# A transformer layer with recurrent mixing, attention and product-key experts

A Trainium2 kernel in Tile, and a series of changes to it. Each change is traced through the code, then its result is given.

Phase 1 normalises the input, runs a two-direction recurrent mixer and a softmax attention, and merges both through gated projections into `x1T`. `mm3` takes each fp32 operand as a high and a low part and adds three products in PSUM; `wload` streams the weights through small rotating tiles. Phase 2 normalises again, scores product keys, picks experts, then runs a dense pass over 128 weight chunks for blocks 0 to 2 and row gathers for block 3. `ple` adds a gated per-layer term half by half, normalises and stores the output. Tracked data dependencies and the slots of each tile tag order all engines.

## The inputs

The reference program's inputs, by name, type and shape:

~~~text
x: float32 [1, 512, 1024]
p: float32 [1, 1, 512, 256]
positions: int32 [1, 512]
g_mix: float32 [1, 1024]
w_in: float32 [1, 1024, 4384]
rw_mu: float32 [1, 1920]
rw_w0: float32 [1, 2, 512]
rw_w2: float32 [1, 2, 64, 512]
rw_a0: float32 [1, 2, 512]
rw_a2: float32 [1, 2, 64, 512]
rw_g2: float32 [1, 128, 512]
rw_k_k: float32 [1, 512]
rw_k_a: float32 [1, 512]
rw_r_k: float32 [1, 512]
rw_gn_w: float32 [1, 512]
rw_gn_b: float32 [1, 512]
mla_g_qa: float32 [1, 256]
mla_w_qup: float32 [1, 256, 768]
mla_g_kva: float32 [1, 128]
mla_w_kvup: float32 [1, 128, 1024]
w_br_rwkv: float32 [1, 512, 1024]
w_br_mla: float32 [1, 512, 1024]
w_out: float32 [1, 1024, 1024]
g_ffn: float32 [1, 1024]
peer_w_q: float32 [1, 1024, 2048]
peer_sub_keys: float32 [1, 8, 2, 128, 128]
peer_u: float32 [1, 16384, 1024]
peer_v: float32 [1, 16384, 1024]
g_ple: float32 [1, 1024]
w_ple_gate: float32 [1, 1024, 1024]
w_ple_proj: float32 [1, 256, 1024]
g_final: float32 [1024]
~~~

## The kernel

This version passes the check below. Parts that the changes do not touch are left out, as marked.

~~~python
import itertools
import math
import numpy as np
import concourse.bass as bass
import concourse.tile as tile
from concourse import mybir
import concourse._compat as _compat
def _quiet(msg, *args, **kwargs):
    pass
_compat.warn_once_per_call_stack = _quiet
_compat.log.warn_once_per_call_stack = _quiet
F32 = mybir.dt.float32
F32R = mybir.dt.float32r
F16 = mybir.dt.float16
I32 = mybir.dt.int32
U32 = mybir.dt.uint32
AF = mybir.ActivationFunctionType
OP = mybir.AluOpType
AX = mybir.AxisListType
PSUM = bass.MemoryType.PSUM
DRAM = bass.MemoryType.DRAM
T, D = 512, 1024
NEXP = 16384
C0 = math.exp(-0.5)
_VEC = [("g_mix", 8), ("mu", 15), ("w0", 8), ("a0", 8), ("k_k", 4), ("k_a", 4), ("r_k", 4),
# ... lines 26 to 30 left out
NVEC = _o
def host_layout(x, p, positions, g_mix, w_in, rw_mu, rw_w0, rw_w2, rw_a0, rw_a2, rw_g2,
# ... lines 33 to 36 left out
    A = {}
# ... lines 38 to 47 left out
    vec = {"g_mix": cols(g_mix[0]), "mu": cols(rw_mu[0]), "w0": cols(rw_w0[0].reshape(-1)),
# ... lines 49 to 51 left out
           "inv": np.tile(inv, 8)[:, None]}
# ... lines 53 to 72 left out
    A["w_pg"] = c(w_ple_gate[0].reshape(4, 2, 128, 2, 512).transpose(3, 0, 2, 1, 4).reshape(8, 128, 1024))
    A["w_pp"] = c(w_ple_proj[0].reshape(2, 128, 1024))
    A["g_ple"] = c(g_ple)
    A["g_fin"] = c(g_final.reshape(1, 1024))
# ... lines 77 to 79 left out
def drive(main, fill):
    for need in main:
        while need > 0:
            got = next(fill, None)
            if got is None:
                break
            need -= got
def phase1(nc, tc, A, dbg):
    s = K()
    pool = tc.alloc_tile_pool
    s.const = const = pool(name="const", bufs=1)
    s.W = W = pool(name="w", bufs=2)
    s.WX, s.E, s.nw = None, 0, 0
    vec = const.tile([128, NVEC], F32, name="vec")
    nc.sync.dma_start(vec, A["vecs"])
    s.V = V = lambda n, i: vec[:, VOFF[n] + i:VOFF[n] + i + 1]
    def wload(src, pl=None, row=False):
        raw = (pl if pl is s.E else s.W).tile([128, 8, 128], F32, name="wraw", bufs=RAWB if pl is s.E else 3)
        nc.sync.dma_start(raw, src)
        s.nw += 1
        pl = pl or (s.WX if s.WX and s.nw % 3 == 0 else s.W)
        hi = pl.tile([128, 8, 128], F32R, name="whi", **(dict(tag="row", bufs=ROWS) if row else {}))
        lo = pl.tile([128, 8, 128], F32R, name="wlo", **(dict(tag="row", bufs=ROWS) if row else {}))
        nc.scalar.activation(hi, raw, AF.Copy)
        nc.vector.tensor_sub(lo, raw, hi.bitcast(F32))
        return hi, lo
    s.wload = wload
    def mm3(out, hi, lo, xh, xl, ks):
        n = len(ks)
        for i, (kw, kx) in enumerate(ks):
            nc.tensor.matmul(out, hi[:, kw], xh[:, kx], start=(i == 0), stop=False)
            nc.tensor.matmul(out, hi[:, kw], xl[:, kx], start=False, stop=False)
            nc.tensor.matmul(out, lo[:, kw], xh[:, kx], start=False, stop=(i == n - 1))
    s.mm3 = mm3
    def split(hi, lo, src):
        nc.scalar.activation(hi, src, AF.Copy)
        nc.vector.tensor_sub(lo, src, hi.bitcast(F32))
    s.split = split
    ones = const.tile([128, 128], F32, name="ones")
    nc.vector.memset(ones, 1.0)
    it = const.tile([128, 128], I32, name="it")
    nc.gpsimd.iota(it, pattern=[[1, 128]], base=0, channel_multiplier=-1)
    itf = const.tile([128, 128], F32, name="itf")
    nc.vector.tensor_copy(itf, it)
    s.ident = ident = const.tile([128, 128], F32, name="ident")
    nc.vector.tensor_scalar(ident, itf, 0.0, None, op0=OP.is_equal)
    mask = const.tile([128, 2, 64], F32, name="mask")
# ... lines 127 to 130 left out
    head2 = const.tile([128, 2], F32, name="head2")
    same = const.tile([128, 128], F32, name="same")
# ... lines 133 to 138 left out
    same64 = const.tile([128, 128], F32, name="same64")
# ... lines 140 to 142 left out
    def mm_tile(shape=(128, 512), tag="mm"):
        return (ppc if tag in "cu" else pp).tile(list(shape), F32, name=tag, tag=tag, bufs=1 if tag == "u" else None)
    s.mm_tile = mm_tile
    def col_sums(ps, sq, ind, first, last):
        for tb in range(4):
            nc.tensor.matmul(ps[:, tb], sq[:, tb * 128:tb * 128 + 128], ind, start=first and tb == 0,
                             stop=last and tb == 3)
    def rsqrt(dst, src, scale, eps, pl, tag):
        sh = list(src.shape)
        m = pl.tile(sh, F32, name=tag + "m", tag=tag + "m", bufs=2)
        r = pl.tile(sh, F32, name=tag + "r", tag=tag + "r", bufs=2)
        t = pl.tile(sh, F32, name=tag + "t", tag=tag + "t", bufs=2)
        nc.vector.tensor_scalar(m, src, scale, eps, op0=OP.mult, op1=OP.add)
        nc.scalar.activation(r, m, AF.Sqrt)
        nc.vector.reciprocal(r, r)
        nc.vector.tensor_mul(t, r, r)
        nc.vector.tensor_mul(t, t, m)
        nc.vector.tensor_scalar(t, t, -0.5, 1.5, op0=OP.mult, op1=OP.add)
        nc.vector.tensor_mul(dst, r, t)
    s.rsqrt = rsqrt
    def spread(ps, r, k, pl=None, tag="spr"):
        if k > 1:
            w = pl.tile([128, 4, k, 128 // k], F32, name="spr", tag=tag)
            nc.vector.tensor_copy(w, r[:, :, :, None].to_broadcast([128, 4, k, 128 // k]))
        for tb in range(4):
            lhs = r[:, tb].to_broadcast([128, 128]) if k == 1 else w[:, tb].rearrange("p k c -> p (k c)")
            nc.tensor.matmul(ps[:, tb * 128:tb * 128 + 128], lhs, ident, start=True, stop=True)
    s.BIG = XN = pool(name="xn", bufs=1, side="right")
    xh = XN.tile([128, 8, T], F32R, name="xh")
    xl = XN.tile([128, 8, T], F32R, name="xl")
    def norm_sum(ps, x, c, pl):
        sq = pl.tile([128, T], F32, name="sq")
        nc.scalar.activation(sq, x, AF.Square)
        col_sums(ps, sq, ones[:, 0:1], c == 0, c == 7)
    def norm_split(ps, src, gname, h, l, pl, keep=None):
        r = pl.tile([128, 4, 1], F32, name="rs")
        rsqrt(r, ps, 1.0 / D, 1e-6, pl, "ns")
        pr = s.mm_tile()
        spread(pr, r, 1)
        for c in range(8):
            xn = pl.tile([128, T], F32, name="xnt")
            nc.vector.scalar_tensor_tensor(xn, src[:, c], V(gname, c), pr, op0=OP.mult, op1=OP.mult)
            split(h[:, c], l[:, c], xn)
            if keep:
                keep(c, xn)
    s.norm_split = norm_split
    X0 = pool(name="x0", bufs=2)
    xT = X0.tile([128, 8, T], F32, name="xT", bufs=1)
    for c in range(8):
        nc.sync.dma_start(xT[:, c], A["xT"][:, c])
    ps = mm_tile((128, 4, 1))
    for c in range(8):
        norm_sum(ps, xT[:, c], c, X0)
    norm_split(ps, xT, "g_mix", xh, xl, X0)
    X0.release()
    def uchunk(oc, tag="mm"):
        hi, lo = wload(A["w_in"][oc])
        ps = mm_tile(tag=tag)
        mm3(ps, hi, lo, xh, xl, [(k, k) for k in range(8)])
        return ps
    UNS = 5200
    s.gdram = gdram = pool(name="gd", bufs=1, space=DRAM)
    gates_d = gdram.tile([16, 128, T], F32, name="gates_d")
    pk_d = gdram.tile([8, 128, 4096], F32, name="pk_d")
    v_d = gdram.tile([128, 8, 8, 64], F32, name="v_d")
    x_d = gdram.tile([128, 2, 32, 32], F32, name="x_d")
    xt_d = gdram.tile([128, 32, 32], F32, name="xt_d")
    MU = pool(name="mu", bufs=2)
    cqn = MU.tile([128, 3, T], F32, name="cqn", bufs=1)
    krs = MU.tile([64, T], F32, name="krs", bufs=1)
    R = pool(name="rw", bufs=1)
    WC = R.tile([128, 2, 4, 8], F32, name="wc")
    bonus = R.tile([128, 4, T], F32, name="bonus")
    lg = R.tile([128, T], F32, name="lg")
    Oa = R.tile([128, 4, T], F32, name="Oa")
    def prep():
        P = pool(name="prep", bufs=2)
        lw = P.tile([128, T], F32, name="lw", bufs=1)
        la = P.tile([128, T], F32, name="la", bufs=1)
        omu = P.tile([128, 15], F32, name="omu", bufs=1)
        hmu = P.tile([128, 15], F32, name="hmu", bufs=1)
# ... lines 224 to 226 left out
        oka = P.tile([128, 4], F32, name="oka", bufs=1)
        nc.vector.tensor_scalar(oka, vec[:, VOFF["k_a"]:VOFF["k_a"] + 4], -1.0, 1.0, op0=OP.mult, op1=OP.add)
        w2 = P.tile([128, 512], F32, name="w2", bufs=1)
        nc.gpsimd.dma_start(w2, A["w2"])
        a2 = P.tile([128, 512], F32, name="a2", bufs=1)
        nc.gpsimd.dma_start(a2, A["a2"])
        upad = [P.tile([128, T + 2], F32, name=f"upad{i}", bufs=1) for i in range(2)]
# ... lines 234 to 237 left out
        def shifted(oc, dst):
            ps = uchunk(oc)
            u = upad[cnt[0] % 2]
            cnt[0] += 1
            nc.scalar.activation(u[:, 1:T + 1], ps, AF.Copy, scale=hmu[:, oc:oc + 1])
            t = P.tile([128, T], F32, name="sht")
            nc.vector.tensor_add(t, u[:, 0:T], u[:, 2:T + 2])
            nc.vector.scalar_tensor_tensor(dst, ps, omu[:, oc:oc + 1], t, op0=OP.mult, op1=OP.add)
        reset = P.tile([128, 8, 64], F32, name="reset", bufs=1)
# ... lines 247 to 250 left out
        B = {}
        def new(name, key, shape=(128, T), bufs=2):
            B[key] = P.tile(list(shape), F32, name=name, bufs=bufs)
            return B[key]
        def u_k(c):
            kS = new("kS", ("k", c))
            kk = new("kk", ("kk", c))
            shifted(4 + c, kS)
            nc.scalar.mul(kk, kS, V("k_k", c))
            sq = P.tile([128, T], F32, name="sht")
            nc.scalar.activation(sq, kk, AF.Square)
            B["sq", c] = sq
        def k_norm(c):
            kk = B["kk", c]
            ps = mm_tile((128, 4, 2), tag="c")
            col_sums(ps, B["sq", c], head2, True, True)
            n2 = P.tile([128, 4, 2], F32, name="n2")
            rn = P.tile([128, 4, 2], F32, name="rn")
            tn = P.tile([128, 4, 2], F32, name="tn")
            nc.vector.tensor_copy(n2, ps)
            nc.scalar.activation(rn, n2, AF.Sqrt)
            nc.vector.tensor_scalar(rn, rn, 1e-12, None, op0=OP.max)
            nc.vector.reciprocal(rn, rn)
            nc.vector.tensor_mul(tn, rn, rn)
            nc.vector.tensor_mul(tn, tn, n2)
            nc.vector.tensor_scalar(tn, tn, -0.5, 1.5, op0=OP.mult, op1=OP.add)
            nc.vector.tensor_mul(rn, rn, tn)
            nc.vector.tensor_scalar(rn, rn, 1e12, None, op0=OP.min)
            pr = mm_tile(tag="c")
            spread(pr, rn, 2, P)
            nc.vector.tensor_mul(kk, kk, pr)
        def u_r(c):
            shifted(c, new("rS", ("r", c)))
        def u_v(c):
            shifted(8 + c, new("vS", ("v", c)))
        def w_a(c, d):
# ... lines 287 to 289 left out
            sg = P.tile([128, T], F32, name="sg", bufs=1)
            nc.scalar.activation(sg, rev(ps, d), AF.Sigmoid, bias=V("w0", d * 4 + c))
            pa = mm_tile(tag="c")
            nc.tensor.matmul(pa, a2[ds_, c * 128:c * 128 + 128], la[ds_], start=True, stop=True)
            a = new("a", ("a", c, d))
            nc.scalar.activation(a, pa, AF.Sigmoid, bias=V("a0", d * 4 + c))
            L = P.tile([128, T], F32, name="L", bufs=1)
            nc.vector.tensor_tensor_scan(L, reset.rearrange("p c t -> p (c t)"), sg, 0.0, op0=OP.mult, op1=OP.add)
            E = new("E", ("E", c, d), (128, 8, 65))
# ... lines 299 to 303 left out
        def abkr(c, d):
            bi, ki = (0, 1) if d == 0 else (1, 0)
            BK = new("bk", ("bk", c, d), (128, 8, 2, 64))
            AR = new("ar", ("ar", c, d), (128, 8, 2, 64))
# ... lines 308 to 310 left out
            nb = P.tile([128, T], F32, name="nb", bufs=1)
# ... lines 312 to 314 left out
            kd = P.tile([128, T], F32, name="kd", bufs=1)
# ... lines 316 to 325 left out
        def gram(c, d):
            AR = B["ar", c, d]
            BKf = B["bk", c, d].rearrange("p c a t -> p c (a t)")
            for q in range(2):
                sl = slice(q * 64, q * 64 + 64)
                gm = P.tile([128, 8, 128], F32, name="gm")
# ... lines 332 to 342 left out
        def bkt_(c, d):
            BKf = B["bk", c, d].rearrange("p c a t -> p c (a t)")
            bkt = P.tile([128, 8, 128], F32, name="bkt", bufs=1)
            for half in range(2):
                pt = mm_tile((128, 4, 128), tag="c")
                for i in range(4):
                    nc.tensor.transpose(pt[:, i], BKf[:, half * 4 + i], ident)
                nc.scalar.activation(bkt[:, half * 4:half * 4 + 4], pt, AF.Copy)
            o = 2048 + (d * 4 + c) * 128
            nc.gpsimd.dma_start(pk_d[:, :, o:o + 128].rearrange("k s t -> s k t"), bkt)
        def v_t(c):
            vS = B["v", c]
            vRS = P.tile([128, 8, 2, 64], F32, name="vRS", bufs=1)
            nc.vector.tensor_copy(vRS[:, :, 0], vS[:, ::-1].rearrange("p (c t) -> p c t", t=64))
            nc.gpsimd.tensor_copy(vRS[:, :, 1], vS.rearrange("p (c t) -> p c t", t=64))
            vtok = P.tile([128, 8, 128], F32, name="vtok", bufs=1)
# ... lines 359 to 365 left out
            t = P.tile([128, T], F32, name="sht")
# ... lines 367 to 402 left out
    def inverse():
        UX = CH.tile([128, 2, 2, 32, 32], F32, name="UX", bufs=1)
        U, X = UX[:, 0], UX[:, 1]
        tmp = CH.tile([128, 2, 256], F32, name="xtmp", tag="sw", bufs=1)
# ... lines 407 to 421 left out
        XTt = CH.tile([128, 32, 32], F32, name="XTt", tag="yv")
# ... lines 423 to 425 left out
    def others():
# ... lines 427 to 432 left out
        for i in range(3):
            sq = MU.tile([128, T], F32, name="gt")
            nc.scalar.activation(sq, cqn[:, i], AF.Square, scale=1.0 / 16 if i < 2 else 1.0 / math.sqrt(128.0))
            col_sums(pss[:, i // 2], sq, ones[:, 0:1], i == 0, i == 2)
        rs = MU.tile([128, 2, 4, 1], F32, name="rs")
# ... lines 438 to 447 left out
    def gates(i0, i1):
        for i in range(i0, i1):
            ps = uchunk(19 + i, "s")
            gt = MU.tile([128, T], F32, name="gt")
            nc.scalar.activation(gt, ps, AF.Sigmoid)
            nc.sync.dma_start(gates_d[i], gt)
            yield UNS
    YM = pool(name="ym", bufs=1, side="right")
    ymla = YM.tile([128, 4, T], F32, name="ymla")
# ... lines 457 to 460 left out
    CH = pool(name="ch", bufs=2)
    M = pool(name="mla", bufs=2, side="right")
    def chain():
        xtv = xt_d.rearrange("(d h c) r k -> d h c r k", d=2, h=8)
        xv = x_d.rearrange("(d h c) b r k -> d c b r h k", d=2, h=8)
        XS = [CH.tile([128, 8, 64], F32, name=f"Xs{i}", bufs=1) for i in range(2)]
        for x in XS:
            nc.gpsimd.memset(x, 0.0)
        S = CH.tile([128, 8, 64], F32, name="S")
        nc.vector.memset(S, 0.0)
        wc = CH.tile([128, 4, 2, 8], F32, name="wcd", bufs=1)
# ... lines 472 to 475 left out
        L = {}
        def load(cc):
            pk = s.BIG.tile([128, 4096], F32, name="pk", tag="xh" if cc % 2 == 0 else "xl")
            nc.gpsimd.dma_start(pk, pk_d[cc])
            yv = CH.tile([128, 2, 8, 64], F32, name="yv")
            nc.gpsimd.dma_start(yv[64:128, 0], v_d[64:128, cc])
            nc.gpsimd.dma_start(yv[0:64, 1], v_d[0:64, cc])
            Xt = CH.tile([128, 8, 32], F32, name="Xt")
# ... lines 484 to 491 left out
        def pre1(cc):
# ... lines 493 to 498 left out
            ax = CH.tile([128, 8, 32], F32, name="ax")
# ... lines 500 to 505 left out
            zv = CH.tile([128, 8, 64], F32, name="zv")
            nc.scalar.activation(zv, pzv, AF.Copy)
            L[cc] += (ax, zv)
        def pre2(cc):
            ax = L[cc][5]
            px = mm_tile((128, 8, 32), tag="c")
            Xs = XS[cc % 2]
            for h in range(8):
                for o in (0, 64):
                    nc.tensor.matmul(px[o:o + 32, h], ax[o + 32:o + 64, h], Xs[o + 32:o + 64, h, 32:64],
                                     start=True, stop=True)
            for o in (0, 64):
                nc.vector.tensor_copy(Xs[o:o + 32, :, 32:64], px[o:o + 32])
# ... lines 519 to 525 left out
        for cc in range(8):
# ... lines 527 to 529 left out
            else:
# ... lines 531 to 534 left out
                z = CH.tile([128, 8, 64], F32, name="z")
# ... lines 536 to 543 left out
            if cc < 7:
                sw = CH.tile([128, 8, 64], F32, name="sw", bufs=1)
# ... lines 546 to 548 left out
            if cc < 7:
# ... lines 550 to 555 left out
                Sn = CH.tile([128, 8, 64], F32, name="S")
# ... lines 557 to 578 left out
            if cc < 7:
                S = Sn
        if dbg:
            nc.sync.dma_start(dbg["oa"], Oa)
        g2 = CH.tile([128, 512], F32, name="g2", tag="sw", bufs=1)
        nc.gpsimd.dma_start(g2, A["g2"])
        yield 2000
        for c in range(4):
# ... lines 587 to 589 left out
            sq = CH.tile([128, T], F32, name="gsq", tag="zv")
# ... lines 591 to 595 left out
            for c in (c - 1, c):
                ps = mm_tile((128, 4, 2), tag="c")
                col_sums(ps, L["sq", c], head2, True, True)
                rstd = CH.tile([128, 4, 2], F32, name="rstd")
# ... lines 600 to 612 left out
    def attn():
        wkv = M.tile([128, 2, 512], F32, name="wkv", bufs=1)
        nc.sync.dma_start(wkv, A["wkv"])
        posi = M.tile([128, T], I32, name="posi", tag="qh")
        nc.sync.dma_start(posi, A["pos"].to_broadcast([128, T]))
        ang = M.tile([128, T], F32, name="ang", tag="kh")
        nc.vector.tensor_copy(ang, posi)
        nc.vector.tensor_scalar(ang, ang, V("inv", 0), None, op0=OP.mult)
        nn = M.tile([128, T], F32, name="nn", tag="rt", bufs=1)
# ... lines 622 to 629 left out
        cosT = M.tile([128, T], F32, name="cosT", bufs=1)
        sinT = M.tile([128, T], F32, name="sinT", bufs=1)
# ... lines 632 to 635 left out
        sgn = M.tile([128, 1], F32, name="sgn", bufs=1)
        pid = M.tile([128, 1], I32, name="pid", bufs=1)
# ... lines 638 to 642 left out
        krt = M.tile([128, T], F32, name="krt", bufs=1)
        kr2 = M.tile([128, T], F32, name="kr2", tag="rt", bufs=1)
# ... lines 645 to 647 left out
        vt = M.tile([128, 4, 512], F32, name="vt", bufs=1)
# ... lines 649 to 653 left out
        YT = {}
        sc_ = 96.0 ** -0.5
        QK, EU = {}, {}
        def proj(h):
            wq = M.tile([128, 2, 128], F32, name="wq")
# ... lines 659 to 662 left out
            qh = M.tile([128, T], F32, name="qh")
            kh = M.tile([128, T], F32, name="kh")
            rt = M.tile([128, T], F32, name="rt", bufs=1)
# ... lines 666 to 674 left out
        def score(n):
            h, qb = divmod(n, 4)
            qh, kh = QK[h]
            ps = mm_tile(tag="s")
            nc.tensor.matmul(ps, qh[0:96, qb * 128:qb * 128 + 128], kh[0:96], start=True, stop=True)
            mx = M.tile([128, 4], F32, name="mx", bufs=6)
            nc.vector.tensor_reduce(mx[:, 0:1], ps, axis=AX.X, op=OP.max)
            nc.vector.tensor_scalar(mx[:, 1:2], mx[:, 0:1], -sc_, None, op0=OP.mult)
            e = M.tile([128, T], F32, name="e", bufs=EB)
            nc.scalar.activation(e, ps, AF.Exp, scale=sc_, bias=mx[:, 1:2], accum_out=mx[:, 2:3])
            nc.vector.reciprocal(mx[:, 3:4], mx[:, 2:3])
            EU[n] = e, mx
        def trans(n):
            e, mx = EU[n]
            pt = mm_tile((128, 4, 128), tag="mm")
            for kb in range(4):
                nc.tensor.transpose(pt[:, kb], e[:, kb * 128:kb * 128 + 128], ident)
            eT = M.tile([128, 4, 128], F32, name="eT", bufs=EB)
            if n % 2:
                nc.scalar.activation(eT, pt, AF.Copy)
            else:
                nc.vector.tensor_copy(eT, pt)
            EU[n] = eT, mx
        def pv(n):
# ... lines 699 to 703 left out
            if n % 8 == 0:
                YT[h // 2] = M.tile([128, 4, 128], F32, name="yt")
# ... lines 706 to 735 left out
    def wbr(b):
        for j in range(4):
            hi, lo = wload(A["w_br"][b * 4 + j])
            for o in range(2):
                oc = j * 2 + o
                ps = mm_tile(tag="mm")
                mm3(ps, hi, lo, yh, yl, [(o * 4 + k, k) for k in range(4)])
                gt = HM.tile([128, T], F32, name="gt")
                nc.gpsimd.dma_start(gt, gates_d[b * 8 + oc])
                yield oc, ps, gt
    HM = pool(name="hm", bufs=2, side="right")
    mp = HM.tile([128, 8, T], F32, name="mp", bufs=1)
    yh = HM.tile([128, 4, T], F32R, name="yh", bufs=1)
    yl = HM.tile([128, 4, T], F32R, name="yl", bufs=1)
    for i in range(4):
        split(yh[:, i], yl[:, i], ymla[:, i])
    for oc, ps, gt in wbr(1):
        nc.vector.tensor_mul(mp[:, oc], gt, ps)
    CH.release()
    ppc.release()
    s.x1T = x1T = s.BIG.tile([128, 8, T], F32, name="x1T", tag="xl")
    nc.sync.dma_start(x1T, A["xT"])
    PL = pool(name="ple", bufs=2)
    praw = W.tile([128, 8, 128], F32, name="wraw", bufs=3)
    nc.sync.dma_start(praw, A["pT"].rearrange("p a (b t) -> p (a b) t", t=128))
    plh = PL.tile([128, 8, 128], F32R, name="ph", bufs=1)
    pll = PL.tile([128, 8, 128], F32R, name="pl", bufs=1)
    split(plh, pll, praw)
    pw = [wload(A["w_pp"][k].rearrange("p (k c) -> p k c", k=8), PL) for k in range(2)]
    H = pool(name="mrg", bufs=2)
    yh = H.tile([128, 4, T], F32R, name="yh", bufs=1)
    yl = H.tile([128, 4, T], F32R, name="yl", bufs=1)
    for i in range(4):
        split(yh[:, i], yl[:, i], Oa[:, i])
    mh = s.BIG.tile([128, 8, T], F32R, name="mh", tag="xh")
    ml = H.tile([128, 8, T], F32R, name="ml", bufs=1)
    for oc, ps, gt in wbr(0):
        nc.vector.tensor_mul(gt, gt, ps)
        nc.vector.tensor_add(gt, gt, mp[:, oc])
        split(mh[:, oc], ml[:, oc], gt)
    s.nsum = mm_tile((128, 4, 1), "s")
    for oc in range(8):
        hi, lo = wload(A["w_out"][oc])
        ps = mm_tile()
        mm3(ps, hi, lo, mh, ml, [(k, k) for k in range(8)])
        nc.vector.tensor_add(x1T[:, oc], x1T[:, oc], ps)
        norm_sum(s.nsum, x1T[:, oc], oc, H)
    H.release()
    HM.release()
    YM.release()
    s.pp_d = gdram.tile([4, 128, D], F32, name="pp_d")
    flat = lambda x: x.rearrange("p k c -> p (k c)")
    for tb in range(4):
        for half in range(2):
# ... lines 790 to 796 left out
            st = PL.tile([128, T], F32, name="pst")
# ... lines 798 to 803 left out
    s.hh = s.BIG.tile([128, 8, T], F32R, name="hh", tag="xh")
    return s
NG = 4
EB = 2
NEG = -3.0e38
GS = 32768.0
NDT = 384
CW, CN = 48, 70
RAWB = 3
PF = 3
ROWS = 3
G0 = 40
LEAD = 5
NA = 4
NS = 84
def phase2(nc, tc, s, A, out, dbg):
    pool = tc.alloc_tile_pool
    V, ident, split = s.V, s.ident, s.split
    BF = mybir.dt.bfloat16
    C2 = pool(name="c2", bufs=1, side="right")
    x1_d = s.gdram.tile([4, 128, D], F32, name="x1_d")
    h2t = C2.tile([128, D], F32, name="h2t")
    gate3 = C2.tile([128, 128], F32, name="gate3")
    e3 = C2.tile([128, 128], I32, name="e3")
    acc = C2.tile([128, D], F32, name="acc")
    pre = C2.tile([128, 128], F32, name="pre")
    def gather(table, hk):
        r = C2.tile([128, D], F32, name="row", bufs=ROWS)
        nc.gpsimd.indirect_dma_start(out=r, out_offset=None, in_=table,
                                     in_offset=bass.IndirectOffsetOnAxis(ap=e3[:, hk:hk + 1], axis=0))
        return r
    def g_unit(u):
# ... lines 836 to 841 left out
        elif u < 256:
            u -= 128
            r = gather(A["v"], u)
            if u == 0:
                nc.vector.tensor_scalar(acc, r, pre[:, 0:1], None, op0=OP.mult)
            else:
                nc.vector.scalar_tensor_tensor(acc, r, pre[:, u:u + 1], acc, op0=OP.mult, op1=OP.add)
    HN = pool(name="hn", bufs=1, side="right")
    hh = s.hh
    hl = HN.tile([128, 8, T], F32R, name="hl")
    PA = pool(name="pa", bufs=2, space=PSUM, side="right")
    PB = {"q": pool(name="pq", bufs=2, space=PSUM, side="right")}
    def pb(shape, tag):
        return PB[tag].tile(list(shape), F32, name=tag, tag=tag)
    s.mm_tile = lambda shape=(128, 512): pb(shape, "q")
    N2 = pool(name="n2", bufs=2)
    def keep(c, xn):
        if c % 4 == 0:
            s.pk = pb((128, 512), "q")
        nc.tensor.transpose(s.pk[:, c % 4 * 128:c % 4 * 128 + 128], xn[:, 384:512], ident)
        if c % 4 == 3:
            nc.scalar.activation(h2t[:, (c - 3) * 128:(c + 1) * 128], s.pk, AF.Copy)
    s.norm_split(s.nsum, s.x1T, "g_ffn", hh, hl, N2, keep)
    for tb in range(4):
        xt = N2.tile([128, D], F32, name="x1t")
        for half in range(2):
            pt = pb((128, 512), "q")
            for i in range(4):
                nc.tensor.transpose(pt[:, i * 128:i * 128 + 128], s.x1T[:, half * 4 + i, tb * 128:tb * 128 + 128], ident)
            nc.scalar.activation(xt[:, half * 512:half * 512 + 512], pt, AF.Copy)
        nc.gpsimd.dma_start(x1_d[tb], xt)
    for x in [N2] + s.left:
        x.release()
    s.pp.release()
    PB["g"] = pool(name="pg", bufs=4, space=PSUM)
    s.WX = pool(name="wx", bufs=1)
    GA = pool(name="ga", bufs=NA)
    RT = pool(name="rt", bufs=2)
    sv = RT.tile([128, 4, 16, 16], F32, name="sv", bufs=1)
    si = RT.tile([128, 4, 16, 16], U32, name="si", bufs=1)
    pT = [RT.tile([128, NDT], F16, name=f"pT{i}", bufs=1) for i in range(4)]
    io8 = RT.tile([128, 128, 8], F16, name="io8", bufs=1)
    nc.gpsimd.iota(io8, pattern=[[1, 128], [0, 8]], base=0, channel_multiplier=0, allow_small_or_imprecise_dtypes=True)
    io16 = RT.tile([128, 16, 16, 8], BF, name="io16", bufs=1)
    nc.gpsimd.iota(io16, pattern=[[1, 16], [0, 128]], base=0, channel_multiplier=0, allow_small_or_imprecise_dtypes=True)
    cands = [RT.tile([128, 8, CN], F32, name=f"cand{i}", bufs=1) for i in range(2)]
    for x in cands:
        nc.gpsimd.memset(x, NEG)
    def acts():
        for i in range(128):
            hi, lo = s.wload(A["uT"][i])
            pa = PA.tile([128, NDT], F32, name="pa")
# ... lines 894 to 898 left out
            ga = GA.tile([128, 12, 32], F32, name="gs", bufs=2) if spill else GA.tile([128, 12, 32], F32, name="ga")
# ... lines 900 to 904 left out
    GAT = []
    act = acts()
    s.gd = s.gdram.tile([12, 128, 128, 32], F32, name="gd")
    ga_d = s.gdram.tile([NS, 128, 12, 32], F32, name="ga_d")
    def routing():
        RW = pool(name="rw", bufs=2)
        sk = RW.tile([128, 16, 128], F32, name="sk", bufs=1)
        nc.sync.dma_start(sk, A["skT"])
        q_ = {}
        def scores(hc):
            qT = q_.pop(hc)
            pq = pb((128, 4, 128), "g")
            for tb in range(4):
                nc.tensor.matmul(pq[:, tb], qT[:, tb * 128:tb * 128 + 128], sk[:, hc], start=True, stop=True)
            sc = RW.tile([128, 4, 128], F32, name="sc")
            nc.scalar.activation(sc, pq, AF.Copy)
            for tb in range(4):
                v, ix, x = sv[:, tb, hc], si[:, tb, hc], sc[:, tb]
                nc.vector.max(v[:, 0:8], x)
                nc.vector.max_index(ix[:, 0:8], v[:, 0:8], x)
                nc.vector.match_replace(x, v[:, 0:8], x, NEG)
                nc.vector.max(v[:, 8:16], x)
                nc.vector.max_index(ix[:, 8:16], v[:, 8:16], x)
        for hc in range(16):
            hi, lo = s.wload(A["w_q"][hc])
            ps = pb((128, T), "q")
            s.mm3(ps, hi, lo, hh, hl, [(k, k) for k in range(8)])
            qT = RW.tile([128, T], F32, name="qT")
            nc.scalar.activation(qT, ps, AF.Copy)
            q_[hc] = qT
            if hc:
                scores(hc - 1)
        yield 1500
        scores(15)
        RW.release()
        OH = pool(name="oh", bufs=2)
        def pick(tb):
# ... lines 942 to 949 left out
            top = OH.tile([128, 8, 16], F32, name="top")
            pos = OH.tile([128, 8, 16], U32, name="pos")
            for h in range(8):
                x = cand[:, h]
                nc.vector.max(top[:, h, 0:8], x)
                nc.vector.max_index(pos[:, h, 0:8], top[:, h, 0:8], x)
                nc.vector.match_replace(x, top[:, h, 0:8], x, NEG)
                nc.vector.max(top[:, h, 8:16], x)
                nc.vector.max_index(pos[:, h, 8:16], top[:, h, 8:16], x)
            ab = OH.tile([128, 2, 16, 8], BF, name="ab")
            t = OH.tile([128, 4, 128], F32, name="abt", bufs=1)
            u = OH.tile([128, 2, 2, 128], F32, name="abu", bufs=1)
            ti = OH.tile([128, 3, 128], U32, name="abi", bufs=1)
# ... lines 963 to 979 left out
            ij = OH.tile([128, 2, 16, 8], F32, name="ij")
            for c in range(2):
                lst = OH.tile([128, 16, 8], BF, name="lst")
                nc.vector.tensor_copy(lst, si[:, tb].rearrange("p (h c) k -> p c k h", c=2)[:, c])
                oh = OH.tile([128, 16, 16, 8], BF, name="ohr", bufs=1)
# ... lines 985 to 989 left out
            ge = OH.tile([128, 8, 16], F32, name="ge")
            zs = OH.tile([128, 8], F32, name="zs")
# ... lines 992 to 995 left out
            gt = (gate3 if tb == 3 else OH.tile([128, 128], F32, name="gtk")).rearrange("p (k h) -> p k h", h=8)
# ... lines 997 to 999 left out
        def group(b):
            st = OH.tile([128, 128, 32], F32, name="st")
            for t8 in range(4):
                t0 = b * 32 + t8 * 8
                sh = [128, 128, 8]
                oj, oi, oh, ol = (OH.tile(sh, F16, name=n) for n in ("oj", "oi", "ohi", "olo"))
# ... lines 1006 to 1038 left out
    def limited():
        for x in act:
            yield x
            if len(GAT) >= NA + NS:
                return
# ... lines 1044 to 1050 left out
    PO = pool(name="po", bufs=1, space=PSUM)
    x1t = s.x1T.rearrange("p c t -> p (c t)").rearrange("p (b d) -> p b d", b=4)
    nc.sync.dma_start(x1t, x1_d.rearrange("b p d -> p b d"))
    po = [PO.tile([128, 2, 512], F32, name=f"po{i}") for i in range(3)]
    s.E = E = pool(name="ex", bufs=2)
    flat = lambda x: x.rearrange("p k c -> p (k c)")
    tr = lambda: PA.tile([128, 512], F32, name="pa")
    def ple_in(tb, xh, xl):
        x2 = x1t[:, tb]
        ss = F3.tile([128, 1], F32, name="ss")
        r = F3.tile([128, 1], F32, name="r")
        nc.scalar.activation(sq, x2, AF.Square, accum_out=ss)
        s.rsqrt(r, ss, 1.0 / D, 1e-6, F3, "fa")
        xg = F3.tile([128, D], F32, name="xg")
        nc.vector.scalar_tensor_tensor(xg, x2, r, gp, op0=OP.mult, op1=OP.mult)
        for half in range(2):
            pt = tr()
            for i in range(4):
                k = half * 4 + i
                nc.tensor.transpose(pt[:, i * 128:i * 128 + 128], xg[:, k * 128:k * 128 + 128], ident)
            ks = slice(half * 4, half * 4 + 4)
            split(xh[:, ks], xl[:, ks], pt.rearrange("p (k t) -> p k t", k=4))
    def ple_mm(xs, z):
        for half in range(2):
            zt = [z(j, half) for j in range(len(xs))]
            for kp in range(4):
                wh, wl = s.wload(A["w_pg"][half * 4 + kp].rearrange("p (k c) -> p k c", k=8))
                for (xh, xl), zj in zip(xs, zt):
                    for k in range(2):
                        ws = slice(k * 512, k * 512 + 512)
                        for x, w in ((xh, wh), (xh, wl), (xl, wh)):
                            nc.tensor.matmul(zj, x[:, kp * 2 + k], flat(w)[:, ws],
                                             start=(kp + k == 0 and x is xh and w is wh), stop=(kp + k == 4 and x is xl))
                yield half, zt
    def ple_out(tb, half, z, st):
        if half == 0:
            st["p"] = F3.tile([128, D], F32, name="ppt")
            nc.gpsimd.dma_start(st["p"], s.pp_d[tb])
            st["ss"] = F3.tile([128, 2], F32, name="fs", bufs=4)
        hs = slice(half * 512, half * 512 + 512)
        x3, ss = x1t[:, tb, hs], st["ss"]
        sg = F3.tile([128, 512], F32, name="sg")
        nc.scalar.activation(sg, z, AF.Sigmoid)
        nc.vector.tensor_mul(sg, sg, st["p"][:, hs])
        nc.vector.tensor_add(x3, x3, sg)
        nc.scalar.activation(sg, x3, AF.Square, accum_out=ss[:, half:half + 1])
        m, r, t = (F3.tile([128, 1], F32, name="f" + n, bufs=6) for n in "mrt")
        if half == 0:
            nc.vector.tensor_scalar(m, ss[:, 0:1], 1.0 / D, 1e-6, op0=OP.mult, op1=OP.add)
            st["m"] = m
            return
        nc.vector.scalar_tensor_tensor(m, ss[:, 1:2], 1.0 / D, st["m"], op0=OP.mult, op1=OP.add)
        nc.scalar.activation(r, m, AF.Sqrt)
        nc.vector.reciprocal(r, r)
        nc.vector.tensor_mul(t, r, r)
        nc.vector.tensor_mul(t, t, m)
        nc.vector.tensor_scalar(t, t, -0.5, 1.5, op0=OP.mult, op1=OP.add)
        nc.vector.tensor_mul(r, r, t)
        for h in range(2):
            hs = slice(h * 512, h * 512 + 512)
            nc.vector.scalar_tensor_tensor(x1t[:, tb, hs], x1t[:, tb, hs], r, gf[:, hs], op0=OP.mult, op1=OP.mult)
            (nc.gpsimd, nc.sync)[h].dma_start(out[0, tb * 128:tb * 128 + 128, hs], x1t[:, tb, hs])
    def ple(tbs, xs, z):
        sts = [{} for _ in tbs]
        for n, (half, zt) in enumerate(ple_mm(xs, z)):
            if n % 4 == 3:
                for tb, zj, st in zip(tbs, zt, sts):
                    ple_out(tb, half, zj, st)
            yield 0
    NL, LT = 116, 4
    nu = 0
    last, G = None, []
    group4 = lambda a, b: [list(range(i, i + 4)) for i in range(a, b, 4)]
    order, fresh, wait = group4(0, NA), group4(NA + NS, 128), group4(NA, NA + NS)
    nf, nw = len(fresh), (NL - NA) // 4 - len(fresh)
    for k in range(nf + nw):
        order.append(fresh.pop(0) if (nf - len(fresh)) * (nf + nw) <= k * nf else wait.pop(0))
    order = sum(order + wait, [])
    G4 = {}
    def load(n):
        if n >= 128:
            return
        i = order[n]
        if i % 4 == 0:
            g4 = G4[i // 4] = E.tile([128, 12, 4, 32], F32, name="g4", bufs=3)
            nc.sync.dma_start(g4.rearrange("p b i t -> p b (i t)"),
                              s.gd[:, :, i:i + 4].rearrange("b j i t -> j b (i t)"))
        if NA <= i < NA + NS:
            GAT[i] = E.tile([128, 12, 32], F32, name="gl", bufs=PF + 1)
            nc.sync.dma_start(GAT[i], ga_d[i - NA])
    for n in range(PF):
        load(n)
    for n, i in enumerate(order):
        if n == NL:
            while len(GAT) < 128:
                next(act)
            HN.release()
            F3 = pool(name="f3", bufs=2, side="right")
            gp = F3.tile([128, D], F32, name="gp", bufs=1)
            nc.sync.dma_start(gp, A["g_ple"].to_broadcast([128, D]))
            gf = F3.tile([128, D], F32, name="gf", bufs=1)
            nc.sync.dma_start(gf, A["g_fin"].to_broadcast([128, D]))
            sq = C2.tile([128, D], F32, name="sq", tag="row", bufs=ROWS)
            XG = s.BIG.tile([128, 4, 8, 128], F32R, name="xg4", tag="xh")
            XF = F3.tile([128, 2, 8, 128], F32R, name="xg2", bufs=1)
            xs = [(XG[:, 2], XG[:, 3]), (XF[:, 0], XF[:, 1]), (XG[:, 0], XG[:, 1])]
            nc.vector.tensor_add(x1t[:, 3], x1t[:, 3], acc)
            ple_in(3, *xs[2])
            last = ple([3], xs[2:], lambda j, h: tr())
        if last and n > NL:
            for _ in range(2):
                next(last, None)
        load(n + PF)
        ready = max([NA + NS] + [j + 1 for j in order[:n + LEAD] if j >= NA + NS])
        while len(GAT) < ready:
            next(act)
        ga = GAT[i]
        nc.vector.tensor_mul(ga, ga, G4[i // 4][:, :, i % 4])
        wh = E.tile([128, NDT], F32R, name="wh", bufs=LT)
        wl = E.tile([128, NDT], F32R, name="wl", bufs=LT)
        split(wh, wl, ga.rearrange("p b t -> p (b t)"))
        pl = E
        if n == 126:
# ... lines 1174 to 1213 left out
def kernel(**inputs):
# ... lines 1215 to 1218 left out
    A = {n: nc.dram_tensor("in_" + n, a.shape, mybir.dt.from_np(a.dtype), kind="ExternalInput").ap()
         for n, a in arrays.items()}
    out = nc.dram_tensor("out_0", (1, T, D), F32, kind="ExternalOutput").ap()
# ... lines 1222 to 1227 left out
~~~

## The check

Each version is built for the chip and then run in the instruction-level simulator with its race detector on. The run must end, and the outputs must be finite and agree with the reference within bounds. A version can fail by a data race (a PSUM bank conflict among them), a semaphore race, a deadlock, NaN or inf, wrong values, a read of memory that it has not written, or a refusal by the build. The simulator fills memory that was never written with NaN and refuses most reads of bytes that still belong to an earlier tile. Tile gives a tile its slot at its first write; tiles of one tag take their slots in the order in which the code first writes them, while other ready work may be reordered; a deadlock over slots is found when the kernel is built.

## Change 1, to the kernel above

~~~diff
--- before.py
+++ after.py
@@ -755,13 +755,7 @@
     ppc.release()
     s.x1T = x1T = s.BIG.tile([128, 8, T], F32, name="x1T", tag="xl")
     nc.sync.dma_start(x1T, A["xT"])
-    PL = pool(name="ple", bufs=2)
-    praw = W.tile([128, 8, 128], F32, name="wraw", bufs=3)
-    nc.sync.dma_start(praw, A["pT"].rearrange("p a (b t) -> p (a b) t", t=128))
-    plh = PL.tile([128, 8, 128], F32R, name="ph", bufs=1)
-    pll = PL.tile([128, 8, 128], F32R, name="pl", bufs=1)
-    split(plh, pll, praw)
-    pw = [wload(A["w_pp"][k].rearrange("p (k c) -> p k c", k=8), PL) for k in range(2)]
+    s.PL = PL = pool(name="ple", bufs=2)
     H = pool(name="mrg", bufs=2)
     yh = H.tile([128, 4, T], F32R, name="yh", bufs=1)
     yl = H.tile([128, 4, T], F32R, name="yl", bufs=1)
@@ -770,6 +764,13 @@
     mh = s.BIG.tile([128, 8, T], F32R, name="mh", tag="xh")
     ml = H.tile([128, 8, T], F32R, name="ml", bufs=1)
     for oc, ps, gt in wbr(0):
+        if oc == 0:
+            praw = PL.tile([128, 8, 128], F32, name="wraw", bufs=1)
+            nc.sync.dma_start(praw, A["pT"].rearrange("p a (b t) -> p (a b) t", t=128))
+            plh = PL.tile([128, 8, 128], F32R, name="ph", bufs=1)
+            pll = PL.tile([128, 8, 128], F32R, name="pl", bufs=1)
+            split(plh, pll, praw)
+            pw = [wload(A["w_pp"][k].rearrange("p (k c) -> p k c", k=8), PL) for k in range(2)]
         nc.vector.tensor_mul(gt, gt, ps)
         nc.vector.tensor_add(gt, gt, mp[:, oc])
         split(mh[:, oc], ml[:, oc], gt)
~~~

This change moves the loading and splitting of praw and the w_pp weights into the first pass of the wbr(0) loop, and takes praw from the ple pool with one buffer. Two things are to be checked: whether plh, pll and both pairs in pw are fully written before the pp_d products read them, and whether the ple pool's added wraw tile fits in SBUF beside mrg, hm and the other open pools.

`wbr(0)` yields `oc = j * 2 + o`, so the pass with `oc == 0` comes first and once. There one DMA writes `praw`, `split(plh, pll, praw)` writes all of `plh` and `pll`, and two `wload` calls write both pairs of `pw`. The `pp_d` loops stand after this loop, so tracked dependencies put their reads behind these writes. `PL` gives `whi` and `wlo` two slots each, one per pair. The raw weights take the three `wraw` slots of `s.W`, each freed by its two readers. The `w_br` pair kept for `o = 1` holds one of two slots in `s.W`, which `pw` does not use.

`praw` takes 8 x 128 x 4 bytes, 4 KiB per partition, in one buffer. The printed tiles of the open pools are, in KiB: `ple` 32 with it, `mrg` 36, `hm` 36, `xn` 32, `w` 28, `rw` 18.25, `mu` 12, `ym` 8, `const` about 4. The sum is about 206, and the SBUF page of the Trainium skill leaves about 208. Both places hold.

Verdict: it passes the check.

Result: the version passed the check.

## Change 2, on top of change 1

~~~diff
--- before.py
+++ after.py
@@ -89,12 +89,13 @@
     pool = tc.alloc_tile_pool
     s.const = const = pool(name="const", bufs=1)
     s.W = W = pool(name="w", bufs=2)
-    s.WX, s.E, s.nw = None, 0, 0
+    s.WX, s.E, s.PL, s.nw = None, 0, 1, 0
     vec = const.tile([128, NVEC], F32, name="vec")
     nc.sync.dma_start(vec, A["vecs"])
     s.V = V = lambda n, i: vec[:, VOFF[n] + i:VOFF[n] + i + 1]
     def wload(src, pl=None, row=False):
-        raw = (pl if pl is s.E else s.W).tile([128, 8, 128], F32, name="wraw", bufs=RAWB if pl is s.E else 3)
+        own = pl is s.E or pl is s.PL
+        raw = (pl if own else s.W).tile([128, 8, 128], F32, name="wraw", bufs={s.E: RAWB, s.PL: 1}[pl] if own else 3)
         nc.sync.dma_start(raw, src)
         s.nw += 1
         pl = pl or (s.WX if s.WX and s.nw % 3 == 0 else s.W)
@@ -150,15 +151,19 @@
     def rsqrt(dst, src, scale, eps, pl, tag):
         sh = list(src.shape)
         m = pl.tile(sh, F32, name=tag + "m", tag=tag + "m", bufs=2)
-        r = pl.tile(sh, F32, name=tag + "r", tag=tag + "r", bufs=2)
+        nc.vector.tensor_scalar(m, src, scale, eps, op0=OP.mult, op1=OP.add)
+        root(dst, m, pl, tag)
+    def root(dst, m, pl, tag):
+        sh = list(m.shape)
+        i = pl.tile(sh, I32, name=tag + "i", tag=tag + "i", bufs=2)
         t = pl.tile(sh, F32, name=tag + "t", tag=tag + "t", bufs=2)
-        nc.vector.tensor_scalar(m, src, scale, eps, op0=OP.mult, op1=OP.add)
-        nc.scalar.activation(r, m, AF.Sqrt)
-        nc.vector.reciprocal(r, r)
-        nc.vector.tensor_mul(t, r, r)
-        nc.vector.tensor_mul(t, t, m)
-        nc.vector.tensor_scalar(t, t, -0.5, 1.5, op0=OP.mult, op1=OP.add)
-        nc.vector.tensor_mul(dst, r, t)
+        nc.vector.tensor_scalar(i, m.bitcast(I32), 1, None, op0=OP.logical_shift_right)
+        nc.vector.tensor_scalar(dst.bitcast(I32), i, -1.0, float(0x5f375a00), op0=OP.mult, op1=OP.add)
+        for _ in range(3):
+            nc.vector.scalar_tensor_tensor(t, dst, -0.5, dst, op0=OP.mult, op1=OP.mult)
+            nc.vector.tensor_mul(t, t, m)
+            nc.vector.scalar_tensor_tensor(dst, t, 1.5, dst, op0=OP.add, op1=OP.mult)
+    s.root = root
     s.rsqrt = rsqrt
     def spread(ps, r, k, pl=None, tag="spr"):
         if k > 1:
@@ -177,7 +182,7 @@
     def norm_split(ps, src, gname, h, l, pl, keep=None):
         r = pl.tile([128, 4, 1], F32, name="rs")
         rsqrt(r, ps, 1.0 / D, 1e-6, pl, "ns")
-        pr = s.mm_tile()
+        pr = s.nm_tile() if keep else mm_tile()
         spread(pr, r, 1)
         for c in range(8):
             xn = pl.tile([128, T], F32, name="xnt")
@@ -266,16 +271,8 @@
             col_sums(ps, B["sq", c], head2, True, True)
             n2 = P.tile([128, 4, 2], F32, name="n2")
             rn = P.tile([128, 4, 2], F32, name="rn")
-            tn = P.tile([128, 4, 2], F32, name="tn")
-            nc.vector.tensor_copy(n2, ps)
-            nc.scalar.activation(rn, n2, AF.Sqrt)
-            nc.vector.tensor_scalar(rn, rn, 1e-12, None, op0=OP.max)
-            nc.vector.reciprocal(rn, rn)
-            nc.vector.tensor_mul(tn, rn, rn)
-            nc.vector.tensor_mul(tn, tn, n2)
-            nc.vector.tensor_scalar(tn, tn, -0.5, 1.5, op0=OP.mult, op1=OP.add)
-            nc.vector.tensor_mul(rn, rn, tn)
-            nc.vector.tensor_scalar(rn, rn, 1e12, None, op0=OP.min)
+            nc.vector.tensor_scalar(n2, ps, 1e-24, None, op0=OP.max)
+            root(rn, n2, P, "kn")
             pr = mm_tile(tag="c")
             spread(pr, rn, 2, P)
             nc.vector.tensor_mul(kk, kk, pr)
@@ -854,23 +851,15 @@
     PB = {"q": pool(name="pq", bufs=2, space=PSUM, side="right")}
     def pb(shape, tag):
         return PB[tag].tile(list(shape), F32, name=tag, tag=tag)
-    s.mm_tile = lambda shape=(128, 512): pb(shape, "q")
+    s.nm_tile = lambda: PA.tile([128, 512], F32, name="pa")
     N2 = pool(name="n2", bufs=2)
     def keep(c, xn):
         if c % 4 == 0:
-            s.pk = pb((128, 512), "q")
+            s.pk = s.nm_tile()
         nc.tensor.transpose(s.pk[:, c % 4 * 128:c % 4 * 128 + 128], xn[:, 384:512], ident)
         if c % 4 == 3:
             nc.scalar.activation(h2t[:, (c - 3) * 128:(c + 1) * 128], s.pk, AF.Copy)
     s.norm_split(s.nsum, s.x1T, "g_ffn", hh, hl, N2, keep)
-    for tb in range(4):
-        xt = N2.tile([128, D], F32, name="x1t")
-        for half in range(2):
-            pt = pb((128, 512), "q")
-            for i in range(4):
-                nc.tensor.transpose(pt[:, i * 128:i * 128 + 128], s.x1T[:, half * 4 + i, tb * 128:tb * 128 + 128], ident)
-            nc.scalar.activation(xt[:, half * 512:half * 512 + 512], pt, AF.Copy)
-        nc.gpsimd.dma_start(x1_d[tb], xt)
     for x in [N2] + s.left:
         x.release()
     s.pp.release()
@@ -935,6 +924,14 @@
             q_[hc] = qT
             if hc:
                 scores(hc - 1)
+            if 5 <= hc < 13:
+                tb, half = divmod(hc - 5, 2)
+                pt = pb((128, 512), "g")
+                for i in range(4):
+                    nc.tensor.transpose(pt[:, i * 128:i * 128 + 128], s.x1T[:, half * 4 + i, tb * 128:tb * 128 + 128], ident)
+                xt = RW.tile([128, 512], F32, name="x1t")
+                nc.scalar.activation(xt, pt, AF.Copy)
+                nc.gpsimd.dma_start(x1_d[tb, :, half * 512:half * 512 + 512], xt)
         yield 1500
         scores(15)
         RW.release()
@@ -1071,7 +1068,7 @@
                 nc.tensor.transpose(pt[:, i * 128:i * 128 + 128], xg[:, k * 128:k * 128 + 128], ident)
             ks = slice(half * 4, half * 4 + 4)
             split(xh[:, ks], xl[:, ks], pt.rearrange("p (k t) -> p k t", k=4))
-    def ple_mm(xs, z):
+    def ple_mm(xs, z, pe):
         for half in range(2):
             zt = [z(j, half) for j in range(len(xs))]
             for kp in range(4):
@@ -1101,19 +1098,14 @@
             st["m"] = m
             return
         nc.vector.scalar_tensor_tensor(m, ss[:, 1:2], 1.0 / D, st["m"], op0=OP.mult, op1=OP.add)
-        nc.scalar.activation(r, m, AF.Sqrt)
-        nc.vector.reciprocal(r, r)
-        nc.vector.tensor_mul(t, r, r)
-        nc.vector.tensor_mul(t, t, m)
-        nc.vector.tensor_scalar(t, t, -0.5, 1.5, op0=OP.mult, op1=OP.add)
-        nc.vector.tensor_mul(r, r, t)
+        s.root(r, m, F3, "fr")
         for h in range(2):
             hs = slice(h * 512, h * 512 + 512)
             nc.vector.scalar_tensor_tensor(x1t[:, tb, hs], x1t[:, tb, hs], r, gf[:, hs], op0=OP.mult, op1=OP.mult)
             (nc.gpsimd, nc.sync)[h].dma_start(out[0, tb * 128:tb * 128 + 128, hs], x1t[:, tb, hs])
     def ple(tbs, xs, z):
         sts = [{} for _ in tbs]
-        for n, (half, zt) in enumerate(ple_mm(xs, z)):
+        for n, (half, zt) in enumerate(ple_mm(xs, z, 3 not in tbs)):
             if n % 4 == 3:
                 for tb, zj, st in zip(tbs, zt, sts):
                     ple_out(tb, half, zj, st)
~~~

This change replaces square root and reciprocal by an integer-seeded Newton routine root, gives s.PL its own wraw buffer, and moves norm_split's phase 2 tiles to PA and the x1_d stores into routing. Two things are to be checked: whether root converges to the inverse square root for every caller's m, and whether all of x1_d is stored from s.x1T before x1t is loaded over it.

Each printed caller passes a positive `m`: `rsqrt` adds 1e-6, `k_norm` takes the maximum with 1e-24, `ple_out` inherits 1e-6 through `st["m"]`. Halving the bits and subtracting from `0x5f375a00` gives a seed within 3.5 percent. The VectorE page of the Trainium skill says integers pass through fp32; below 2^31 that rounds the seed by under 100 units of 2^-23. A Newton step turns error e into about 1.5 e², so three give 0.0018, 5e-6, then fp32 rounding.

`divmod(hc - 5, 2)` for `hc` 5 to 12 gives all 4 x 2 pairs, and each stores 512 columns of `x1_d`. No yield stands inside that loop. `PO` needs 3 x 2 banks beside the 2 of `PA`, all 8, so `pq` and `pg`, which `routing` uses, are closed before `x1t` is loaded. That load then waits for the stores and for the transposes reading `s.x1T`. In `PA`, `pr` keeps one slot and the two `s.pk` tiles take the other in turn, freed by each copy.

Verdict: it passes the check.

Result: the version passed the check.

## Change 3, to the kernel above

~~~diff
--- before.py
+++ after.py
@@ -1057,6 +1057,7 @@
     tr = lambda: PA.tile([128, 512], F32, name="pa")
     def ple_in(tb, xh, xl):
         x2 = x1t[:, tb]
+        sq = C2.tile([128, D], F32, name="sq", tag="row", bufs=ROWS)
         ss = F3.tile([128, 1], F32, name="ss")
         r = F3.tile([128, 1], F32, name="r")
         nc.scalar.activation(sq, x2, AF.Square, accum_out=ss)
@@ -1094,7 +1095,7 @@
         nc.vector.tensor_mul(sg, sg, st["p"][:, hs])
         nc.vector.tensor_add(x3, x3, sg)
         nc.scalar.activation(sg, x3, AF.Square, accum_out=ss[:, half:half + 1])
-        m, r, t = (F3.tile([128, 1], F32, name="f" + n, bufs=6) for n in "mrt")
+        m, r, t = (F3.tile([128, 1], F32, name="f" + n) for n in "mrt")
         if half == 0:
             nc.vector.tensor_scalar(m, ss[:, 0:1], 1.0 / D, 1e-6, op0=OP.mult, op1=OP.add)
             st["m"] = m
@@ -1150,7 +1151,6 @@
             nc.sync.dma_start(gp, A["g_ple"].to_broadcast([128, D]))
             gf = F3.tile([128, D], F32, name="gf", bufs=1)
             nc.sync.dma_start(gf, A["g_fin"].to_broadcast([128, D]))
-            sq = C2.tile([128, D], F32, name="sq", tag="row", bufs=ROWS)
             XG = s.BIG.tile([128, 4, 8, 128], F32R, name="xg4", tag="xh")
             XF = F3.tile([128, 2, 8, 128], F32R, name="xg2", bufs=1)
             xs = [(XG[:, 2], XG[:, 3]), (XF[:, 0], XF[:, 1]), (XG[:, 0], XG[:, 1])]
~~~

This change allocates sq inside each ple_in call instead of once at NL, and gives the fm, fr and ft tiles the F3 pool's default of two buffers. Two things are to be checked: whether each sq finds a free slot among the tiles of tag row, and whether the half 1 m finds a free fm slot while every st["m"] still to be read keeps its own.

Tag `row` in `C2` has `ROWS = 3` slots of 4 KiB. A gathered `r` with `u >= 128` is freed by the multiply into `acc`. Each new `sq` is written by one `AF.Square` and read by nothing, since only `ss` is used. Its slot is free when that instruction ends, so this place holds.

`ple` runs `ple_out` for every block of `tbs` in half 0, and four weight loads later for every block in half 1. All four blocks leave through `ple_out`; beside block 3's `xs[2:]`, `xs` sets out two further pairs, so `ple_mm` can run two blocks on each weight load.

In a call of two blocks, half 0 writes one `m` each, and both `fm` slots wait in `st["m"]`. Half 1 of the first block needs a third slot for the output of `nc.vector.scalar_tensor_tensor(m, ss[:, 1:2], 1.0 / D, st["m"], ...)`. The first slot is released only after this same instruction has read it. The second is released by the second block's half 1, whose own `fm` tile is ordered behind the waiting one. With 2 of 2 held, the circle is closed.

Verdict: it deadlocks.

Result: the version deadlocked.

~~~text
DeadlockException: Deadlock detected!
Tile fm_18367 (needed by I-18370, InstTensorScalarPtr from kernel.py::1103) is waiting for a slot of tag 'fm' (without tag= or offset=, a tile's tag is its name) of pool 'f3' (bufs=2); all of that tag's slots are held by fm_18274, fm_18286.
If the tiles on a line above must be live at the same time, raise bufs= for their tag or give some of them another tag.
  line 1222, in kernel: with tile.TileContext(nc, schedule_with_timeline_sim=True) as tc:
~~~

## Change 4, to the kernel above

This one passes the check and is taken as given; a later change starts from it.

~~~diff
--- before.py
+++ after.py
@@ -1086,7 +1086,7 @@
         if half == 0:
             st["p"] = F3.tile([128, D], F32, name="ppt")
             nc.gpsimd.dma_start(st["p"], s.pp_d[tb])
-            st["ss"] = F3.tile([128, 2], F32, name="fs", bufs=4)
+            st["ss"] = F3.tile([128, 2], F32, name="fs")
         hs = slice(half * 512, half * 512 + 512)
         x3, ss = x1t[:, tb, hs], st["ss"]
         sg = F3.tile([128, 512], F32, name="sg")
~~~

## Change 5, on top of change 4

~~~diff
--- before.py
+++ after.py
@@ -1057,6 +1057,7 @@
     tr = lambda: PA.tile([128, 512], F32, name="pa")
     def ple_in(tb, xh, xl):
         x2 = x1t[:, tb]
+        sq = C2.tile([128, D], F32, name="sq", tag="row", bufs=ROWS)
         ss = F3.tile([128, 1], F32, name="ss")
         r = F3.tile([128, 1], F32, name="r")
         nc.scalar.activation(sq, x2, AF.Square, accum_out=ss)
@@ -1094,7 +1095,7 @@
         nc.vector.tensor_mul(sg, sg, st["p"][:, hs])
         nc.vector.tensor_add(x3, x3, sg)
         nc.scalar.activation(sg, x3, AF.Square, accum_out=ss[:, half:half + 1])
-        m, r, t = (F3.tile([128, 1], F32, name="f" + n, bufs=6) for n in "mrt")
+        m, r, t = (F3.tile([128, 1], F32, name="f" + n) for n in "mrt")
         if half == 0:
             nc.vector.tensor_scalar(m, ss[:, 0:1], 1.0 / D, 1e-6, op0=OP.mult, op1=OP.add)
             st["m"] = m
@@ -1150,7 +1151,6 @@
             nc.sync.dma_start(gp, A["g_ple"].to_broadcast([128, D]))
             gf = F3.tile([128, D], F32, name="gf", bufs=1)
             nc.sync.dma_start(gf, A["g_fin"].to_broadcast([128, D]))
-            sq = C2.tile([128, D], F32, name="sq", tag="row", bufs=ROWS)
             XG = s.BIG.tile([128, 4, 8, 128], F32R, name="xg4", tag="xh")
             XF = F3.tile([128, 2, 8, 128], F32R, name="xg2", bufs=1)
             xs = [(XG[:, 2], XG[:, 3]), (XF[:, 0], XF[:, 1]), (XG[:, 0], XG[:, 1])]
~~~

This change allocates sq inside each ple_in call instead of once at NL, and lowers the fm, fr and ft tiles to the F3 pool's two buffers. Two things are to be checked: whether a free fm slot exists when the half 1 m is first written from st["m"], and whether each sq gets a slot of tag row in the order in which that tag's tiles are first written.

`ple` calls `ple_out` on every block of `tbs` when `n % 4 == 3`: all of half 0 first, all of half 1 four weight loads later. Block 3 alone needs two `fm` slots. `xs` sets out two further pairs, `(XG[:, 2], XG[:, 3])` and `(XF[:, 0], XF[:, 1])`, so `ple_mm` can run two blocks on each weight load.

With two blocks in a call, `nc.vector.tensor_scalar(m, ss[:, 0:1], ...)` fills both slots, and `st["m"]` keeps both alive. Half 1 of the first block writes a new `m` while reading its `st["m"]`. It needs a slot to start, yet its own read would release the first one. The second slot waits for the second block's half 1, whose `fm` tile comes later in the order of that tag. None of the two slots can come free. The same stalled instructions read `ss`, so both `fs` slots stay held as well, and the next block's `ss` waits behind them as a consequence.

Each `sq` of tag `row` has one writer and no reader, so its slot returns when the `AF.Square` ends. That place holds, but the build deadlocks on `fm`.

Verdict: it deadlocks.

Result: the version deadlocked.

~~~text
DeadlockException: Deadlock detected!
Tile fm_18367 (needed by I-18370, InstTensorScalarPtr from kernel.py::1103) is waiting for a slot of tag 'fm' (without tag= or offset=, a tile's tag is its name) of pool 'f3' (bufs=2); all of that tag's slots are held by fm_18274, fm_18286.
Tile fs_18450 (needed by I-18455, InstActivation from kernel.py::1097) is waiting for a slot of tag 'fs' (without tag= or offset=, a tile's tag is its name) of pool 'f3' (bufs=2); all of that tag's slots are held by fs_18268, fs_18280.
If the tiles on a line above must be live at the same time, raise bufs= for their tag or give some of them another tag.
  line 1222, in kernel: with tile.TileContext(nc, schedule_with_timeline_sim=True) as tc:
~~~

## Change 6, on top of change 2

~~~diff
--- before.py
+++ after.py
@@ -1072,7 +1072,8 @@
         for half in range(2):
             zt = [z(j, half) for j in range(len(xs))]
             for kp in range(4):
-                wh, wl = s.wload(A["w_pg"][half * 4 + kp].rearrange("p (k c) -> p k c", k=8))
+                wh, wl = s.wload(A["w_pg"][half * 4 + kp].rearrange("p (k c) -> p k c", k=8),
+                                 E if pe and kp % 2 else s.W)
                 for (xh, xl), zj in zip(xs, zt):
                     for k in range(2):
                         ws = slice(k * 512, k * 512 + 512)
@@ -1084,7 +1085,7 @@
         if half == 0:
             st["p"] = F3.tile([128, D], F32, name="ppt")
             nc.gpsimd.dma_start(st["p"], s.pp_d[tb])
-            st["ss"] = F3.tile([128, 2], F32, name="fs", bufs=4)
+            st["ss"] = F3.tile([128, 2], F32, name="fs")
         hs = slice(half * 512, half * 512 + 512)
         x3, ss = x1t[:, tb, hs], st["ss"]
         sg = F3.tile([128, 512], F32, name="sg")
@@ -1092,7 +1093,7 @@
         nc.vector.tensor_mul(sg, sg, st["p"][:, hs])
         nc.vector.tensor_add(x3, x3, sg)
         nc.scalar.activation(sg, x3, AF.Square, accum_out=ss[:, half:half + 1])
-        m, r, t = (F3.tile([128, 1], F32, name="f" + n, bufs=6) for n in "mrt")
+        m, r, t = (F3.tile([128, 1], F32, name="f" + n) for n in "mrt")
         if half == 0:
             nc.vector.tensor_scalar(m, ss[:, 0:1], 1.0 / D, 1e-6, op0=OP.mult, op1=OP.add)
             st["m"] = m
~~~

This change places ple_mm's odd-kp w_pg weights in E when pe is set and the rest in s.W, and gives the fs, fm, fr and ft tiles two buffers each. Two things are to be checked: whether E is open with free wraw, whi and wlo slots when ple_mm loads into it, and whether two fm slots cover every pending st["m"] together with the half 1 m computed from it.

`s.E = E = pool(name="ex", bufs=2)` opens `E` before the loop over `order`, and `pl = E` still names it in each pass. A `wload` into it takes `wraw` from `RAWB = 3` slots and `whi` and `wlo` from two each. The two instructions of the split free a raw tile, and six matmuls per block free a pair. None of these releases needs an `fm` slot, so the weights close no circle.

`ple_out` runs half 0 for every block in `tbs`, then half 1 for every block. `xs` sets out two pairs beside the `xs[2:]` of block 3. With two blocks in a call, half 0 fills both `fm` slots, kept by `st["m"]`. Half 1 of the first block must write a third `m` in the instruction that reads the first. The first slot is released only by its own read. The second slot is released by the second block's half 1, whose `m` stands behind it in the tag's order. Nothing can move. Those instructions also read `ss`, so both `fs` slots stay held and a following block's `ss` waits too.

Verdict: it deadlocks.

Result: the version deadlocked.

~~~text
DeadlockException: Deadlock detected!
Tile fm_18450 (needed by I-18453, InstTensorScalarPtr from kernel.py::1101) is waiting for a slot of tag 'fm' (without tag= or offset=, a tile's tag is its name) of pool 'f3' (bufs=2); all of that tag's slots are held by fm_18357, fm_18369.
Tile fs_18547 (needed by I-18552, InstActivation from kernel.py::1095) is waiting for a slot of tag 'fs' (without tag= or offset=, a tile's tag is its name) of pool 'f3' (bufs=2); all of that tag's slots are held by fs_18351, fs_18363.
If the tiles on a line above must be live at the same time, raise bufs= for their tag or give some of them another tag.
  line 1216, in kernel: with tile.TileContext(nc, schedule_with_timeline_sim=True) as tc:
~~~

## Change 7, on top of change 2

~~~diff
--- before.py
+++ after.py
@@ -924,14 +924,6 @@
             q_[hc] = qT
             if hc:
                 scores(hc - 1)
-            if 5 <= hc < 13:
-                tb, half = divmod(hc - 5, 2)
-                pt = pb((128, 512), "g")
-                for i in range(4):
-                    nc.tensor.transpose(pt[:, i * 128:i * 128 + 128], s.x1T[:, half * 4 + i, tb * 128:tb * 128 + 128], ident)
-                xt = RW.tile([128, 512], F32, name="x1t")
-                nc.scalar.activation(xt, pt, AF.Copy)
-                nc.gpsimd.dma_start(x1_d[tb, :, half * 512:half * 512 + 512], xt)
         yield 1500
         scores(15)
         RW.release()
@@ -1055,6 +1047,7 @@
     tr = lambda: PA.tile([128, 512], F32, name="pa")
     def ple_in(tb, xh, xl):
         x2 = x1t[:, tb]
+        sq = C2.tile([128, D], F32, name="sq", tag="row", bufs=ROWS)
         ss = F3.tile([128, 1], F32, name="ss")
         r = F3.tile([128, 1], F32, name="r")
         nc.scalar.activation(sq, x2, AF.Square, accum_out=ss)
@@ -1072,7 +1065,8 @@
         for half in range(2):
             zt = [z(j, half) for j in range(len(xs))]
             for kp in range(4):
-                wh, wl = s.wload(A["w_pg"][half * 4 + kp].rearrange("p (k c) -> p k c", k=8))
+                wh, wl = s.wload(A["w_pg"][half * 4 + kp].rearrange("p (k c) -> p k c", k=8),
+                                 E if pe and kp % 2 else s.W)
                 for (xh, xl), zj in zip(xs, zt):
                     for k in range(2):
                         ws = slice(k * 512, k * 512 + 512)
@@ -1092,7 +1086,7 @@
         nc.vector.tensor_mul(sg, sg, st["p"][:, hs])
         nc.vector.tensor_add(x3, x3, sg)
         nc.scalar.activation(sg, x3, AF.Square, accum_out=ss[:, half:half + 1])
-        m, r, t = (F3.tile([128, 1], F32, name="f" + n, bufs=6) for n in "mrt")
+        m, r = (F3.tile([128, 1], F32, name="f" + n, bufs=6) for n in "mr")
         if half == 0:
             nc.vector.tensor_scalar(m, ss[:, 0:1], 1.0 / D, 1e-6, op0=OP.mult, op1=OP.add)
             st["m"] = m
~~~

This change removes the transposes and x1_d stores from routing, allocates sq in each ple_in call, places odd-kp w_pg weights in E when pe is set, and drops t. Two things are to be checked: whether each sq in ple_in gets a slot of tag row while the sq at NL stays declared, and whether x1_d is written in full before x1t is loaded from it.

`ple_in` assigns `sq` itself, so the name is local there. The `sq` declared at `NL` is then written by no `ple_in`, and a tile takes its slot only at its first write, so it occupies none of the `ROWS = 3` slots. Each local `sq` is written by one `AF.Square`, is read by nothing, and gives its slot back when that ends. This place holds. The dropped `t` had no writer either, since `root` keeps its own.

`x1_d` is a DRAM tile of 4 x 128 x 1024 elements. In the version it starts from, `routing` fills it with eight stores, `nc.gpsimd.dma_start(x1_d[tb, :, half * 512:half * 512 + 512], xt)`, for `hc` 5 to 12. The diff deletes that branch. The line `nc.sync.dma_start(x1t, x1_d.rearrange("b p d -> p b d"))` stays: it has no write to wait for and reads every element unwritten, which the simulator holds as NaN. Its destination is the storage of `s.x1T`, so on a chip all four blocks would lose their valid values before `ple_in` reads them. A chip would load unrelated bytes, so the fault is real there too.

Verdict: it produces NaN or inf.

Result: the version produced NaN or inf.

~~~text
NonfiniteError: x1_d_5517 has 524288 nan elements, 100%
~~~
